# A change to a kernel

A Trainium2 kernel in raw Bass. Each change is traced through the code before it is run; then its result is given, and at the end why.

## The inputs

From the reference program:

~~~python
D_MODEL = 1024
BATCH = 1
SEQ = 512
DEPTH = 2
GRID_W = 64
CTX_LEN = 256
HEAD_DIM = 64
ROPE_BASE = 10000.0
EPS = 1e-6
NEG = -1e30
A_Q_HEADS = D_MODEL // (2 * HEAD_DIM)
A_KV_HEADS = 2
WINDOW = 128
BLOCK = 128
B_DV = 128
B_DK = 64
B_HEADS = D_MODEL // (2 * B_DV)
GATE_RANK = 16
GATE_TAU = 16.0
GLA_CHUNK = 64
C_HEADS = D_MODEL // HEAD_DIM
NA_ROWS = 8
NA_COLS = 16
NA_QCOLS = 16
NA_KCOLS = 32
D_FF = -(-8 * D_MODEL // (3 * 256)) * 256
A_Q = A_Q_HEADS * HEAD_DIM
A_KV = A_KV_HEADS * HEAD_DIM
B_QK = B_HEADS * B_DK
B_V = B_HEADS * B_DV
AB_SIZES = (A_Q, A_KV, A_KV, B_QK, B_QK, B_V, B_V, GATE_RANK, GATE_RANK)
AB_SPLITS = [int(s) for s in np.cumsum(AB_SIZES)[:-1]]
AB_IN = int(sum(AB_SIZES))
AB_OUT = A_Q + B_V
N_EVEN = (DEPTH + 1) // 2
N_ODD = DEPTH // 2
kernel_name = "hybrid_window_gla_natten_dit_block"
_drawn_inputs = setup_inputs
def setup_inputs(seed: int = 0) -> dict:
    key = jax.random.key(seed)
    ks = jax.random.split(key, 24)
    f32 = jnp.float32
    nrm = lambda k, shape, fan_in: jax.random.normal(k, shape, f32) * fan_in ** -0.5
    gain = lambda k, shape: 1.0 + 0.02 * jax.random.normal(k, shape, f32)
    return {
        "x": jax.random.normal(ks[0], (BATCH, SEQ, D_MODEL), f32),
        "c": jax.random.normal(ks[1], (BATCH, D_MODEL), f32),
        "ctx": jax.random.normal(ks[2], (BATCH, CTX_LEN, D_MODEL), f32),
        "c_ctx": jax.random.normal(ks[3], (D_MODEL,), f32),
        "w_mod": 0.5 * nrm(ks[4], (DEPTH, D_MODEL, 6 * D_MODEL), D_MODEL),
        "b_mod": 0.02 * jax.random.normal(ks[5], (DEPTH, 6 * D_MODEL), f32),
        "g_mix_pre": gain(ks[6], (DEPTH, D_MODEL)),
        "g_mix_post": gain(ks[7], (DEPTH, D_MODEL)),
        "g_ffn_pre": gain(ks[8], (DEPTH, D_MODEL)),
        "g_ffn_post": gain(ks[9], (DEPTH, D_MODEL)),
        "w_ffn_in": nrm(ks[10], (DEPTH, D_MODEL, 2 * D_FF), D_MODEL),
        "w_ffn_out": nrm(ks[11], (DEPTH, D_FF, D_MODEL), D_FF),
        "ab_w_in": nrm(ks[12], (N_EVEN, D_MODEL, AB_IN), D_MODEL),
        "ab_w_out": nrm(ks[13], (N_EVEN, AB_OUT, D_MODEL), AB_OUT),
        "a_sink": jax.random.normal(ks[14], (N_EVEN, A_Q_HEADS), f32),
        "gla_gate_f_w": nrm(ks[15], (N_EVEN, GATE_RANK, B_QK), GATE_RANK),
        "gla_gate_f_b": 0.1 * jax.random.normal(ks[16], (N_EVEN, B_QK), f32),
        "gla_gate_b_w": nrm(ks[17], (N_EVEN, GATE_RANK, B_QK), GATE_RANK),
        "gla_gate_b_b": 0.1 * jax.random.normal(ks[18], (N_EVEN, B_QK), f32),
        "gla_norm_g": gain(ks[19], (N_EVEN, B_V)),
        "na_w_in": nrm(ks[20], (N_ODD, D_MODEL, 3 * D_MODEL), D_MODEL),
        "na_w_out": nrm(ks[21], (N_ODD, D_MODEL, D_MODEL), D_MODEL),
        "na_rel_bias": 0.1 * jax.random.normal(ks[22], (N_ODD, C_HEADS, 2 * NA_ROWS - 1, 2 * NA_COLS - 1), f32),
    }
def setup_inputs(seed=0):
    import zlib
    import numpy as np
    out = dict(_drawn_inputs(seed))
    spreads = {}
    factors = {'g_mix_pre': 4.401,
     'g_mix_post': 7.03,
     'g_ffn_pre': 5.18,
     'g_ffn_post': 7.042,
     'a_sink': 64.0,
     'gla_gate_f_b': 5.285,
     'gla_gate_b_b': 6.475,
     'gla_norm_g': 8.0,
     'na_rel_bias': 8.0}
    for name, (base, spread) in spreads.items():
        noise = np.random.default_rng([zlib.crc32(name.encode()), seed]).standard_normal(out[name].shape)
        drawn = base * np.exp(spread * noise) if base else spread * noise
        out[name] = __import__('jax').numpy.asarray(drawn.astype(out[name].dtype))
    for name, factor in factors.items():
        out[name] = (out[name] * factor).astype(out[name].dtype)
    return out
~~~

## The kernel

This version passes the check below. Parts that the changes do not touch are left out, as marked.

~~~python
from contextlib import ExitStack
import numpy as np
import concourse.bass as bass
from concourse import mybir
F32, F32R, BF16 = mybir.dt.float32, mybir.dt.float32r, mybir.dt.bfloat16
ALU, ACT = mybir.AluOpType, mybir.ActivationFunctionType
AX = mybir.AxisListType.X
P = 128
D = 1024
KT = D // P
SEQ, CTX = 512, 256
LT, CT = SEQ // P, CTX // P
NT = LT + CT
TOK = SEQ + CTX
DFF = 2816
FT = DFF // P
FH = FT // 2
# ... lines 18 to 36 left out
VR = AKV + 2 * RANK
def near_runs(t):
    return {0: [(0, 4)], LT - 1: [(2 * t, 2), (2 * t - 2, 2)]}.get(t, [(2 * t, 3), (2 * t - 1, 1)])
def constants():
# ... lines 41 to 53 left out
    col = lambda i: 8 * (i // 64) + i % 8
# ... lines 55 to 64 left out
def weight_units(a):
# ... lines 66 to 73 left out
    def ffn_in(name, l, js):
        begin(name)
        for j in js:
            fm(a["w_ffn_in"][l], [(0, j * P, P)])
            fm(a["w_ffn_in"][l], [(0, DFF + j * P, P)])
    def rows(name, w, ks):
# ... lines 80 to 103 left out
    ffn_in("fi0C", 0, range(FT))
    rows("fo0C", a["w_ffn_out"][0], range(FT))
# ... lines 106 to 110 left out
    for k in range(KT):
        tm(w, k, [(0, 2 * D, D)])
    begin("v1C")
    for k in range(KT):
        tm(w, k, [(0, 2 * D, D)])
    rows("out1L", a["na_w_out"][0], range(KT))
    for half in range(2):
        ffn_in(("fi1L", half), 1, range(FH * half, FH * half + FH))
        rows(("fo1L", half), a["w_ffn_out"][1], range(FH * half, FH * half + FH))
# ... lines 120 to 122 left out
def projection_steps():
    rows = {(0, 0): 3, (0, 1): 3, (1, 0): 2, (1, 1): 2, (2, 0): 2, (2, 1): 2, (3, 0): 2}
    steps, m = {}, 3 * KT
    for at, n in rows.items():
        steps.setdefault(at, []).append(("rows", list(range(m, m + n))))
# ... lines 128 to 142 left out
def modulation_plan(start):
    hooks, before = {}, {}
    def spread(phase, at, first, last, unit_of, lead):
        todo = list(range(first, last))
# ... lines 147 to 152 left out
    half = [start["fi0L", h] for h in range(2)]
    spread(("fi0L", 0), range(3, 11), 5 * KT, 8 * KT, lambda j: half[0] + 2 * j, 5)
    spread(("fi0L", 1), range(1, 9), 8 * KT, 11 * KT, lambda j: half[1] + 2 * j, 5)
# ... lines 156 to 181 left out
def build(nc, a, out):
# ... lines 183 to 194 left out
    for name, n in (("fi0C", 2 * FT), ("fo0C", FT), ("v1C", KT)):
# ... lines 196 to 198 left out
    with ExitStack() as ctx:
        def sb(name, shape, dt=F32, scope=ctx):
            return scope.enter_context(nc.sbuf_tensor(name, shape, dt))
        x_res = sb("x_res", [P, NT, D])
# ... lines 203 to 208 left out
            state = sb("state", [P, 11, 4, P], scope=early)
        with ExitStack() as early:
            sb("before", [P, D], scope=early)
            rel = sb("rel", [P, 2, 8, BIAS_RUN], scope=early)
            on1 = sb("on1", [P, 2 * P], scope=early)
# ... lines 214 to 219 stand in the diff
        junk = sb("junk", [P, D], BF16)
        ident = sb("ident", [P, P])
        near_b = sb("near_b", [P, LT, 2 * P], BF16)
        window_b = sb("window_b", [P, 7 * P], BF16)
        tri = sb("tri", [P, 2, P])
# ... lines 225 to 229 left out
        gate_col = sb("gate_col", [P, 4, 2, KT])
# ... lines 231 to 246 left out
        with ExitStack() as s1:
# ... lines 248 to 264 left out
            with ExitStack() as s2:
                sb("fence1", [P, D], scope=s2)
# ... lines 267 to 274 left out
        with ExitStack() as s1:
            hid_hi = sb("hid_hi", [P, FH * SEQ], F32R, scope=s1)
            hid_lo = sb("hid_lo", [P, FH * SEQ], F32R, scope=s1)
            y_half = sb("y_half", [P, LT, D], scope=s1)
# ... lines 279 to 282 left out
        with ExitStack() as s1:
            c_q = sb("c_q", [P, KT, SEQ], scope=s1)
            c_k = sb("c_k", [P, KT, TOK], scope=s1)
            c_v = sb("c_v", [P, NT, D], scope=s1)
# ... lines 287 to 292 left out
        PS = ctx.enter_context(nc.psum_tensor("ps", [P, 8, 512], F32))
        def ps(bank, lo, hi, p0=0, p1=P):
            return PS[p0:p1].rearrange("p b n -> p (b n)")[:, bank * 512 + lo:bank * 512 + hi]
        def sem(name):
            return ctx.enter_context(nc.semaphore(name))
        landed = [sem(f"w_landed{i}") for i in range(RAW)]
        mod_landed = [sem(f"mod_landed{i}") for i in range(MOD_SPARE + MOD_HOLD)]
        (consts_in, par_in, x_in, gw_zero, gw_in, rel_in, stored) = map(sem, (
            "consts_in", "par_in", "x_in", "gw_zero", "gw_in", "rel_in", "stored"))
        gl_min, gl_av, r_out, r_turned, r_in, rope_in = map(sem, ("gl_min", "gl_av", "r_out", "r_turned", "r_in", "rope_in"))
        ident_in, masks_done, c_zero = sem("ident_in"), sem("masks_done"), sem("c_zero")
        w_lo_dve, mod_used, pre_half = sem("w_lo_dve"), sem("mod_used"), sem("pre_half")
# ... lines 305 to 311 stand in the diff
            "post_y", "post_ssq", "post_ms", "post_rs", "post_n", "post_x"))
        (v_act, v_dve, fe_act, fe_dve, rope_m, rope_done, bo_done, fe1_act) = map(sem, (
            "v_act", "v_dve", "fe_act", "fe_dve", "rope_m", "rope_done", "bo_done", "fe1_act"))
        (ff_silu, ff_full, ff_hi, ff_lo, half_done) = map(sem, ("ff_silu", "ff_full", "ff_hi", "ff_lo", "half_done"))
        at_b, v_mixed = sem("at_b"), sem("v_mixed")
        (at_sa, at_sb, at_r, at_m, at_p, at_ta, at_tb, at_t5, at_ea, at_eb, at_e5, at_o) = map(sem, (
            "at_sa", "at_sb", "at_r", "at_m", "at_p", "at_ta", "at_tb", "at_t5", "at_ea", "at_eb", "at_e5", "at_o"))
        (at_shift, at_sink, at_den, at_rinv, at_rr, at_rc, at_on, at_hi, at_lo) = map(sem, (
            "at_shift", "at_sink", "at_den", "at_rinv", "at_rr", "at_rc", "at_on", "at_hi", "at_lo"))
        (gl_z, gl_abs, gl_exp, gl_ln, gl_la, gl_cum, gl_eq, gl_ek, gl_dec, gl_q, gl_k, gl_kt, gl_ktc) = map(sem, (
            "gl_z", "gl_abs", "gl_exp", "gl_ln", "gl_la", "gl_cum", "gl_eq", "gl_ek", "gl_dec", "gl_q", "gl_k",
            "gl_kt", "gl_ktc"))
        (gl_ds, gl_u, gl_s, gl_att, gl_msk, gl_o, gl_ssq, gl_ms, gl_rs, gl_on, gl_f, gl_full, gl_hi, gl_lo) = map(
            sem, ("gl_ds", "gl_u", "gl_s", "gl_att", "gl_msk", "gl_o", "gl_ssq", "gl_ms", "gl_rs", "gl_on", "gl_f",
                  "gl_full", "gl_hi", "gl_lo"))
        TM = [("v0", 6), ("out0L", 4), ("out0C", 2), (("fo0L", 0), 4), (("fo0L", 1), 4), ("fo0C", 2), ("v1L", 4),
              ("v1C", 2), ("out1L", 4), (("fo1L", 0), 4), (("fo1L", 1), 4)]
# ... lines 329 to 332 left out
        PRE = {"mix0": 0, "ffn0L": 6, "ffn0C": 10, "mix1": 12, "ffn1L": 18}
        POST = {"out0L": 0, "out0C": 4, "fo0L": 6, "fo0C": 10, "out1L": 12, "fo1L": 16}
        FI = {("fi0L", 0): 0, ("fi0L", 1): FH, "fi0C": 2 * FH, ("fi1L", 0): 4 * FH, ("fi1L", 1): 5 * FH}
# ... lines 336 to 357 left out
        def mod_place(m):
# ... lines 359 to 361 left out
            return mod_early[:, n, :] if n < MOD_RING else \
                (gate_b[:, 1, :], xs[:, 0, :], xs[:, 1, :], full[:].rearrange("p k n -> p (k n)"))[n - MOD_RING]
# ... lines 364 to 368 left out
        def mod_load(eng, m):
# ... lines 370 to 373 left out
            eng.dma_start(mod_place(m), a["w_mod"][l, k * P:(k + 1) * P, i * D:(i + 1) * D])\
# ... lines 375 to 377 left out
        for phase in (("fi0L", 0), ("fi0L", 1), "fi0C"):
# ... lines 379 to 383 left out
        def in0_rows(i, half):
            return [m for name, x in in0_steps.get((i, half), ()) if name == "rows" for m in x]
        def row_place(b):
            if b in (3, 4):
                return att_m[:, b % 2, 0:256]
            return gate_b[:, b % 2, 0:256] if b < 3 else mod_row[:, b % 2, :]
# ... lines 390 to 400 left out
        def bcast(ap, n):
            return bass.AP(ap.tensor, ap.offset, [list(x) for x in ap.ap] + [[0, n]])
# ... lines 403 to 417 left out
                return (dst.rearrange("p (b r c) -> p r b c", b=8, c=8), src.rearrange("p (r b c) -> p r b c", b=8, c=8))
            return dst, src
        def rel_load(g, part=0):
            b, r = divmod(part, 8)
            p = 64 * b + 8 * r
# ... lines 423 to 430 stand in the diff
                     "fo0C": (pre_lo, PRE["mix1"] + LT)}
        def post_place(name, i):
            return x_res[:, LT + i % 2, :] if name in ("out1L", "fo1L") else full[:].rearrange("p k n -> p (k n)")
        def post_add(eng, name, i, t):
            eng.wait_ge(post_n, POST[name] + i + 1)
            eng.tensor_tensor(x_res[:, t, :], x_res[:, t, :], post_place(name, i), ALU.add).then_inc(post_x, 1)
        posts_before = {"mix0": 0, "ffn0L": 4, "ffn0C": 6, "ffn1L": 0}
        PRE_MOD = {"mix0": (0, 0), "ffn0L": (3, 1), "ffn0C": (3, 1), "mix1": (6, 2), "ffn1L": (9, 3)}
        def pre_bank(name, n):
            if name == "ffn1L":
                return 2 * (n - PRE[name])
            return {"mix0": 2, "ffn0L": 0}.get(name, 4) + 2 * (n % 2)
        def tm_bank(name, i):
            return {"out0L": (4, 6, 0, 2), "out0C": (4, 6), "v1C": (4, 6)}.get(name, (0, 2, 4, 6))[i]
        def free_full(eng, name, i):
# ... lines 446 to 450 left out
            if name == "ffn1L":
# ... lines 452 to 464 left out
        def _(sync):
            sync.dma_start(ident[:], a["k_ident"]).then_inc(ident_in, 16)
# ... lines 467 to 516 left out
            for t in L_TILES:
                sync.wait_ge(post_x, POST["fo1L"] + t + 1)
# ... lines 519 to 521 left out
        def _(pool):
# ... lines 523 to 536 left out
            def pre(name, i):
                n = PRE[name] + i
                root(ssq_pre[:, n:n + 1], ms_pre[:, n:n + 1], rs_pre[:, n:n + 1], D, n, pre_ssq, pre_ms, pre_rs)
# ... lines 540 to 548 left out
            pool.wait_ge(w_used, sp("out0L"))
# ... lines 550 to 557 left out
            for i in range(LT):
                post("out0L", i)
                if i == 2:
                    pre("ffn0L", 0)
                    feed(sp("out0C") + 1)
            feed(sp("out0C") + 2)
            for i in range(1, LT):
                pre("ffn0L", i)
                feed(sp("out0C") + i + 2)
            feed(sp(("fi0L", 0)) + RING - 1)
            for i in range(CT):
                post("out0C", i)
# ... lines 570 to 572 left out
            for j in range(LT + 1):
                if j < LT:
                    post("fo0L", j)
                    post_add(pool, "fo0L", j, j)
# ... lines 577 to 579 left out
            for i in range(CT):
                post("fo0C", i)
# ... lines 582 to 587 left out
            for p, (t, g, f) in enumerate(PAIRS[1]):
                if p % 2 == 0 and 0 < p <= 2 * RING:
                    feed(sp("out1L") + p // 2 - 1)
                if p == 0:
                    pool.wait_ge(rel_in, 16 * 32)
                for x in range(2):
# ... lines 594 to 596 left out
                    for first, n in near_runs(t):
                        top = BIAS_RUN - 1 - 8 * (first - 2 * t + 2)
                        run = rel[:, g, 7 - (2 * f + x), top:top + 1]
                        run = bass.AP(run.tensor, run.offset, [list(run.ap[0]), [-8, n], [-BIAS_ROW, 8], [-1, 8]])
# ... lines 601 to 604 left out
                if p < 4:
# ... lines 606 to 608 left out
                    u, rows = (2, 0, 3, 1)[p], slice(0, 64) if p % 2 == 0 else slice(64, P)
                    pool.wait_ge(at_b, 2 * (p + 1))
                    pool.tensor_copy(v_mix[rows, p // 2, :], c_v[rows, u, :]).then_inc(v_mixed, 1)
                    pool.wait_ge(v_mixed, p + 1)
            feed(sp("out1L") + 7)
            for i in range(LT):
                post("out1L", i)
                if i:
                    pre("ffn1L", i - 1)
            feed(sp(("fi1L", 0)))
            pre("ffn1L", LT - 1)
            feed(sp(("fi1L", 0)) + 1)
            feed(sp(("fo1L", 1)) + FH - 1)
            for i in range(LT):
                post("fo1L", i)
        @block.scalar
        def _(act):
# ... lines 626 to 632 left out
            def feed(s):
                while fed[0] <= min(s, n_units - 1):
# ... lines 635 to 639 left out
                    act.activation(w_hi[:, u % RING, 0:width], w_raw[:, u % RAW, 0:width],
                                   ACT.Copy).then_inc(w_hi_done, 1)
                    fed[0] += 1
            def mod_copy(b):
                act.wait_ge(mod_used, KT * (b + 1))
                if b >= 2:
                    act.wait_ge(mod_turned, b - 1)
                act.activation(row_place(b), ps(mod_bank(b), 0, 256), ACT.Copy).then_inc(mod_copied, 1)
# ... lines 648 to 651 left out
            def pre_high(name, i, tiles):
                n, t = PRE[name] + i, tiles[i]
                lc, (b, j) = int(t >= LT), PRE_MOD[name]
                act.wait_ge(pre_tr, n + 1)
                free_full(act, name, i)
                act.wait_ge(mod_der, 2 * j + 1)
                act.wait_ge(mod_done, b + 1)
                for k in range(KT // 2):
                    last = act.activation(*turned(name, t, k, n), ACT.Identity, bias=mod_col[:, b, lc, k:k + 1], scale=pre_a[:, j, lc, k:k + 1])
# ... lines 661 to 663 left out
                act.activation(tile_of(h_hi, name, t), full_tile(name, t), ACT.Copy).then_inc(pre_hi, 1)
            def post_square(name, i, k_units=None):
                n = POST[name] + i
                if k_units is None:
                    act.wait_ge(post_y, n_y[name] + i + 1)
                    src = y_half[:, i, :]
                else:
# ... lines 671 to 682 stand in the diff
                    f = f0 + j
                    feed(s + 2 * j + RING - 1)
                    act.wait_ge(w_used, s + 2 * j + 1)
                    if f >= 2:
                        act.wait_ge(ff_full, f - 1)
                    act.activation(silu_g[:, f % 2, 0:width], ps(2 * (f % 2), 0, width), ACT.Silu)\
                        .then_inc(ff_silu, 1)
                    feed(s + 2 * j + RING)
                    act.wait_ge(ff_full, f + 1)
                    act.activation(hid_hi[:, j * width:(j + 1) * width], hid_f[:, f % 2, 0:width], ACT.Copy)\
                        .then_inc(ff_hi, 1)
                    feed(s + 2 * j + RING + 1)
                    if hooks and j in hooks:
                        hooks[j]()
                    for m in mod_next.get((name, j), ()):
                        mod_load(act, m)
            def attention(layer, meanwhile):
                pairs, q0, c0 = PAIRS[layer], PAIR0[layer], CHUNK0[layer]
                prob = (prob0, prob1)[layer]
                def evacuate(p):
# ... lines 703 to 706 left out
                    act.activation(turned_probs(layer, p)[:, 0, 0:m], ps(4, 0, m), ACT.Copy).then_inc(at_ea, 1)
                    if s_cols(layer, p) > m:
                        act.wait_ge(at_t5, fifths(layer, p))
                        act.activation(turned_probs(layer, p)[:, :, m:m + P],
                                       ps(4, 0, 2 * P).rearrange("p (x n) -> p x n", x=2), ACT.Copy).then_inc(at_e5, 1)
# ... lines 712 to 719 left out
                def inverse_rows(c):
# ... lines 721 to 723 left out
                    act.activation(mixed_out(layer), ps(6 + (c0 + c) % 2, 2 * P, 4 * P), ACT.Copy).then_inc(at_rc, 1)
                def high(c):
# ... lines 726 to 728 left out
                    if layer == 0:
                        act.activation(h_hi[:, f:f + 2, t * P:(t + 1) * P], src, ACT.Copy).then_inc(at_hi, 1)
                        return
                    for i in range(2):
                        dst, order = group_out(layer, t, g, f + i)
                        last = act.activation(dst(h_hi), order(src[:, i]), ACT.Copy)
# ... lines 735 to 764 left out
            mod_copy(0)
            mod_copy(1)
# ... lines 767 to 771 left out
            for t in range(NT):
                wait_tm(act, "v0", t, KT)
                act.activation(b_v[:, t, :], ps(t, 0, BV), ACT.Copy).then_inc(v_act, 1)
            mod_copy(2)
            def in0_unit(i):
                act.wait_ge(w_used, sp("in0") + i + 1)
                lat, con = ps(2 * (i % 2), 0, SEQ), ps(2 * (i % 2) + 1, 0, CTX)
                if i >= 8:
                    dst = a_k if i == 8 else a_q[:, i - 9]
                    act.activation(dst[:, SEQ:], con, ACT.Copy).then_inc(fe_act, 1)
                    return
                if i < 2:
                    dst, fn, scale = b_k[:, i], ACT.Copy, 1.0
                    if i == 0:
                        act.wait_ge(masks_done, 1)
                elif i < 4:
                    dst, fn, scale = b_q[:, i - 2], ACT.Copy, SCALE
# ... lines 789 to 798 left out
            def gla_square(t):
                act.wait_ge(gl_o, t + 1)
# ... lines 801 to 803 left out
            for i in range(13):
                feed(sp("in0") + i + 2)
                if i == 1:
# ... lines 807 to 812 left out
                    mod_copy(3)
# ... lines 814 to 817 left out
                if i == 3:
                    mod_copy(4)
# ... lines 820 to 823 left out
                in0_unit(i)
                if i == 1:
                    gla_decay(0)
                    gla_decay(1)
                if i == 2:
# ... lines 829 to 836 stand in the diff
                if i == 2:
                    feed(sp("out0C") + 1)
                    pre_square("ffn0L", 0, L_TILES, (post_x, POST["out0L"] + 1))
            feed(sp("out0C") + 2)
            for i in range(1, LT):
                pre_square("ffn0L", i, L_TILES, (post_x, POST["out0L"] + i + 1))
                feed(sp("out0C") + i + 2)
            for i in range(LT):
                pre_high("ffn0L", i, L_TILES)
                feed(sp("out0C") + i + 6)
            feed(sp(("fi0L", 0)) + RING - 1)
            for i in range(CT):
                post_square("out0C", i, KT)
            for i in range(CT):
# ... lines 851 to 859 stand in the diff
                                      pre_square("mix1", i - 1, L_TILES, (post_x, POST["fo0L"] + i)) if i else None))
                     for j in range(LT + 1)}
# ... lines 862 to 867 stand in the diff
            for i in range(CT):
                pre_square("mix1", LT + i, range(NT), (post_x, POST["fo0C"] + i + 1))
            feed(sp("qk1") + RING - 1)
            for i in range(16):
                s = sp("qk1") + i
# ... lines 873 to 877 left out
                if KT <= i < KT + 4:
                    for part in range(8 * (i - KT), 8 * (i - KT) + 8):
                        act.dma_start(*rel_load(part // 16, part % 16)).then_inc(rel_in, 16)
                if i < KT:
                    act.activation(c_q[:, i, :], ps(bank, 0, SEQ), ACT.Copy, scale=SCALE).then_inc(fe1_act, 1)
# ... lines 883 to 892 stand in the diff
                    act.activation(c_v[:, t, :], ps(tm_bank(name, i), 0, D), ACT.Copy).then_inc(v_act, 1)
                feed(sp(name) + KT + RING - 1)
            feed(sp("v1C") + 1)
            layer1_values("v1L", L_TILES)
            feed(sp("v1C") + 7)
            attention(1, lambda: layer1_values("v1C", C_TILES))
            feed(sp("out1L") + 7)
            for i in range(LT):
                post_square("out1L", i, KT)
                if i:
                    pre_square("ffn1L", i - 1, L_TILES, (post_x, POST["out1L"] + i))
            pre_high("ffn1L", 0, L_TILES)
            feed(sp(("fi1L", 0)))
            pre_square("ffn1L", 3, L_TILES, (post_x, POST["out1L"] + 4))
            pre_high("ffn1L", 1, L_TILES)
# ... lines 908 to 914 stand in the diff
            for i in range(LT):
                post_square("fo1L", i)
        @block.vector
        def _(dve):
            def pre_scale(name, i, tiles):
# ... lines 920 to 925 left out
            def pre_modulate(name, i, tiles):
                n, lc, (b, j) = PRE[name] + i, int(tiles[i] >= LT), PRE_MOD[name]
                dve.wait_ge(pre_tr, n + 1)
                free_full(dve, name, i)
                dve.wait_ge(mod_der, 2 * j + 1)
                dve.wait_ge(mod_done, b + 1)
                for k in range(KT // 2, KT):
                    last = dve.tensor_scalar(*turned(name, tiles[i], k, n), pre_a[:, j, lc, k:k + 1], mod_col[:, b, lc, k:k + 1], ALU.mult, ALU.add)
# ... lines 934 to 943 left out
                    pre_modulate(name, i, tiles)
                    if 2 <= i + 2 < len(tiles):
                        pre_scale(name, i + 2, tiles)
                    pre_low(name, i, tiles)
            def post_norm(name, i, t, k_units=None):
# ... lines 949 to 955 stand in the diff
                    dve.wait_ge(*full_free[name])
                dve.scalar_tensor_tensor(post_place(name, i), src, rs_post[:, n:n + 1], gate_b[:, lc, :], ALU.mult,
                                         ALU.mult).then_inc(post_n, 1)
                if name != "fo0L":
                    post_add(dve, name, i, t)
            def take_half(name, k_units):
                for i in range(LT):
                    wait_tm(dve, name, i, k_units)
                    dve.tensor_copy(y_half[:, i, :], ps(2 * i, 0, D)).then_inc(half_done, 1)
            def add_half(name, short, i, k_units):
                wait_tm(dve, name, i, k_units)
                dve.wait_ge(half_done, LT * (1 + (short == "fo1L")))
                dve.tensor_tensor(y_half[:, i, :], y_half[:, i, :], ps(2 * i, 0, D), ALU.add).then_inc(post_y, 1)
            def modulation(b):
# ... lines 970 to 972 left out
                bias = bass.AP(bias.tensor, bias.offset, [list(bias.ap[0]), [0, 2], [1, KT]])
                rows = ps(column_bank(b), 0, 256).rearrange("p (j g v) -> p v g j", j=2, g=4)[:, 0:2]
                dve.tensor_tensor(mod_col[:, b].rearrange("p v (g j) -> p v g j", j=2), rows,
# ... lines 976 to 981 left out
                gain = bass.AP(gain.tensor, gain.offset, [list(gain.ap[0]), [0, 2], [1, KT]])
                dve.wait_ge(mod_done, b + 1)
                if i in (1, 4):
                    dve.scalar_tensor_tensor(pre_a[:, 2 * l + which], mod_col[:, b], 1.0, gain, ALU.add,
                                             ALU.mult).then_inc(mod_der, 1)
                else:
                    dve.tensor_tensor(gate_col[:, 2 * l + which], mod_col[:, b], gain, ALU.mult).then_inc(mod_der, 1)
# ... lines 989 to 994 left out
            def ffn_in(name, n_js, width, hooks=None):
                s, f0 = sp(name), FI[name]
                for j in range(n_js):
                    f = f0 + j
                    dve.wait_ge(w_used, s + 2 * j + 2)
                    dve.wait_ge(ff_silu, f + 1)
                    if f >= 2:
                        dve.wait_ge(ff_lo, f - 1)
                    dve.tensor_tensor(hid_f[:, f % 2, 0:width], silu_g[:, f % 2, 0:width],
                                      ps(2 * (f % 2) + 1, 0, width), ALU.mult).then_inc(ff_full, 1)
                    if by_dve[s]:
                        feed(s + 2 * j + 1 + RING)
                    dve.wait_ge(ff_hi, f + 1)
                    dve.tensor_tensor(hid_lo[:, j * width:(j + 1) * width], hid_f[:, f % 2, 0:width],
                                      hid_hi[:, j * width:(j + 1) * width].bitcast(F32), ALU.subtract)\
                        .then_inc(ff_lo, 1)
                    if hooks and j in hooks:
                        hooks[j]()
                    if by_dve[s]:
                        feed(s + 2 * j + 2 + RING)
            def attention(layer):
# ... lines 1016 to 1050 left out
                def shift(c):
# ... lines 1052 to 1054 left out
                    heads = bass.AP(heads.tensor, heads.offset, [list(heads.ap[0]), [1, 2], [4, 2]])
# ... lines 1056 to 1119 left out
            rows = [ps(6 + b, 0, 3 * VR).rearrange("p (t n) -> p t n", t=3) for b in range(2)]
            for b in range(2):
                dve.tensor_copy(r_tok[:, 3 * b:3 * b + 3, :], rows[b][:, :, AKV:VR]).then_inc(r_out, 1)
            for b in range(2):
                dve.tensor_copy(a_v[:, 3 * b:3 * b + 3, :], rows[b][:, :, 0:AKV]).then_inc(v_dve, 1)
# ... lines 1125 to 1301 left out
            for i in range(LT):
                add_half(("fo1L", 1), "fo1L", i, FH)
                if i:
                    post_norm("fo1L", i - 1, i - 1)
            post_norm("fo1L", LT - 1, LT - 1)
        @block.tensor
        def _(pe):
            readers = {}
            def claim(*banks):
                for b in banks:
                    for s, v in readers.pop(b, ()):
                        pe.wait_ge(s, v)
            def read_by(banks, *who):
                for b in banks:
                    readers[b] = who
# ... lines 1317 to 1381 left out
            def modulation_rows(todo):
                for m in todo:
                    b, k = divmod(m, KT)
                    bank = mod_bank(b)
                    if k == 0:
                        claim(bank)
# ... lines 1388 to 1393 left out
                    if k == KT - 1:
                        read_by((bank,), (mod_copied, b + 1))
            def modulation_columns(b):
                bank = column_bank(b)
                claim(bank)
                pe.wait_ge(mod_copied, b + 1)
                for j in range(2):
                    mm = pe.transpose(ps(bank, j * P, (j + 1) * P), row_place(b)[:, j * P:(j + 1) * P], ident[:])
                mm.then_inc(mod_turned, 1)
                read_by((bank,), (mod_done, b + 1))
            def pre_turn(name, tiles):
                for i in tiles:
                    n = PRE[name] + i
                    b = pre_bank(name, n)
                    claim(b, b + 1)
                    pe.wait_ge(pre_xs, n + 1)
                    for k in range(KT):
# ... lines 1411 to 1427 stand in the diff
                    f = f0 + j
                    if j == 0 and halves:
                        for half in range(2):
                            pe.wait_ge(pre_lo, PRE[halves] + (half + 1) * LT // 2)
                            for up in range(2):
                                bank = 2 * (f % 2) + up
                                if half == 0:
                                    claim(bank)
                                at, n = half * width // 2, width // 2
                                fm_unit(s + up, [(ps(bank, at, at + n), col0 + at, n)], half == 1)
                                read_by((bank,), (ff_full, f + 1) if up else (ff_silu, f + 1))
                        continue
                    for up in range(2):
                        bank = 2 * (f % 2) + up
                        claim(bank)
                        fm_unit(s + 2 * j + up, [(ps(bank, 0, width), col0, width)])
                        read_by((bank,), (ff_full, f + 1) if up else (ff_silu, f + 1))
                    if hooks and j in hooks:
                        hooks[j]()
                    modulation_rows(mod_hooks.get((name, j), ()))
# ... lines 1448 to 1453 left out
            def attention(layer, start):
                pairs, q0, c0 = PAIRS[layer], PAIR0[layer], CHUNK0[layer]
                prob = (prob0, prob1)[layer]
                def scores(p):
# ... lines 1458 to 1460 left out
                    claim(*banks[0], *banks[1])
                    runs = [key_runs(layer, t, x) for x in range(2)]
                    for i in range(len(runs[0])):
                        for x in range(2):
                            rows = slice(64 * x, 64 * x + 64)
                            if layer == 0:
                                q, kk = a_q[rows, f, t * P:(t + 1) * P], a_k[rows]
                            else:
                                q, kk = c_q[rows, 4 * g + f, t * P:(t + 1) * P], c_k[rows, 4 * g + f]
                            at, col, width = runs[x][i]
                            mm = pe.matmul(ps(scores_bank(layer, p, x), at, at + width), q, kk[:, col:col + width],
# ... lines 1472 to 1474 left out
                    for x in range(2):
                        read_by(banks[x], (at_r, 2 * (q0 + p) + x + 1))
# ... lines 1477 to 1482 left out
                def turns(p):
                    n = s_cols(layer, p) // P
                    for x in range(2):
                        pe.wait_ge(at_p, 2 * (q0 + p) + x + 1)
                        claim(4 + x)
                        for j in range(min(n, 4)):
                            mm = pe.transpose(ps(4 + x, j * P, (j + 1) * P), probs(p, x, j), ident[:])
                        (mm.then_inc(at_ta, 1) if x == 0 else mm.then_inc(at_tb, 1))
                    read_by((4,), (at_ea, q0 + p + 1))
                    read_by((5,), (at_eb, q0 + p + 1))
                    if n > 4:
                        claim(4)
                        for x in range(2):
                            mm = pe.transpose(ps(4, x * P, (x + 1) * P), probs(p, x, 4), ident[:])
                        mm.then_inc(at_t5, 1)
                        read_by((4,), (at_e5, fifths(layer, p)))
# ... lines 1499 to 1507 left out
                def values(p):
                    t, g, f = pairs[p]
                    bank, at = 6 + (c0 + p // 2) % 2, P * (p % 2)
                    if p % 2 == 0:
                        claim(bank)
# ... lines 1513 to 1526 left out
                def norms(c):
                    bank = 6 + (c0 + c) % 2
                    pe.wait_ge(at_rinv, c0 + c + 1)
                    for i in range(2):
                        for x in range(2):
                            r = sm[:, (c0 + c) % 2, 3, 2 * i + x:2 * i + x + 1]
                            mm = pe.matmul(ps(bank, (2 + i) * P, (3 + i) * P, 64 * x, 64 * x + 64),
                                           bass.AP(r.tensor, r.offset, [list(r.ap[0]), [0, 64]]), ident[:],
# ... lines 1535 to 1552 left out
            pe.transpose(ps(6, 0, 96), par_rows[0:96, 0, :], ident[0:96, 0:96]).then_inc(par_turned, 1)
            pe.transpose(ps(7, 0, 84), par_rows[0:84, 1, :], ident[0:84, 0:84]).then_inc(par_turned, 1)
# ... lines 1555 to 1570 left out
            for t in range(NT):
                read_by((t,), (v_act, t + 1))
            read_by((6, 7), (v_dve, 2))
            pe.wait_ge(r_out, 2)
            claim(2, 6)
            for t in range(NT):
                mm = pe.matmul(ps(*(6, t * P, (t + 1) * P) if t < LT else (2, (t - LT) * P, (t - LT + 1) * P), 0, 32),
                               r_tok[:, t, :], ident[:], start=True, stop=True)
            mm.then_inc(r_turned, 1)
            read_by((2, 6), (r_in, 1))
            modulation_rows(range(2 * KT, 3 * KT))
            def gla_z(n):
                bank, t = 4 + n % 2, GLA_TILES[n]
                claim(bank)
# ... lines 1585 to 1588 left out
                read_by((bank,), (gl_abs, n + 1))
            def gla_cum(n):
                bank = (4, 5, 4, 5, 6, 4)[n]
                claim(bank)
# ... lines 1593 to 1597 left out
                read_by((bank,), (gl_ek, n + 1))
            def gla_keys(n):
                bank, t = (5, 6, 4, 5, 6, 4)[n], GLA_TILES[n]
                claim(bank)
                pe.wait_ge(gl_k, n + 1)
                for m in range(4):
                    mm = pe.transpose(ps(bank, m * P, (m + 1) * P), kg[:, m, t * P:(t + 1) * P], ident[:])
                mm.then_inc(gl_kt, 1)
                read_by((bank,), (gl_ktc, n + 1))
            def gla_change(i):
                claim(4 + i % 2, 6 + i % 2)
                if i == 0:
                    pe.wait_ge(gl_ktc, NT)
                for hh in range(2):
                    for m in range(4):
                        bank = 4 + 2 * (m // 2) + i % 2
                        chunk = (f_order, b_order)[m // 2][i]
                        t, rows = chunk // 2, slice(64 * (chunk % 2), 64 * (chunk % 2) + 64)
                        head = 2 * (m % 2) + hh
                        mm = pe.matmul(ps(bank, (m % 2) * P, (m % 2 + 1) * P, 64 * hh, 64 * hh + 64),
                                       kg_t[rows, t, m * P + 64 * hh:m * P + 64 * hh + 64],
                                       b_v[rows, t, head * P:(head + 1) * P], start=True, stop=True)
                mm.then_inc(gl_ds, 1)
                read_by((4 + i % 2, 6 + i % 2), (gl_u, i + 1))
            def gla_scores(t):
                claim(4, 5)
# ... lines 1624 to 1626 left out
                for d in range(2):
                    for h in range(4):
                        m, rows = 2 * d + h // 2, slice(64 * (h % 2), 64 * (h % 2) + 64)
                        mm = pe.matmul(ps(4 + h % 2, (2 * d + h // 2) * P, (2 * d + h // 2 + 1) * P), kg[rows, m, cols],
                                       qg[rows, m, cols], start=True, stop=True)
                mm.then_inc(gl_att, 1)
                read_by((4, 5), (gl_msk, t + 1))
            def gla_out(t):
                claim(6, 7)
# ... lines 1636 to 1644 left out
                for d in range(2):
                    for half in range(2):
                        chunk = 2 * t + half
                        i = (f_order, b_order)[d].index(chunk)
                        for h in range(4) if i else ():
                            m, rows = 2 * d + h // 2, slice(64 * (h % 2), 64 * (h % 2) + 64)
                            mm = pe.matmul(ps(6 + h % 2, (h // 2) * P, (h // 2 + 1) * P, 64 * half, 64 * half + 64),
                                           qg[rows, m, chunk * CH:(chunk + 1) * CH], state[rows, i - 1, m, :],
                                           start=False, stop=d == 1, skip_group_check=True)
                mm.then_inc(gl_o, 1)
                read_by((6, 7), (gl_on, t + 1))
            def gla_turn(t):
                pe.wait_ge(gl_on, t + 1)
                claim(4)
                for h in range(4):
                    mm = pe.transpose(ps(4, h * P, (h + 1) * P), gla_on[:, t % 2, h * P:(h + 1) * P], ident[:])
                mm.then_inc(gl_f, 1)
                read_by((4,), (gl_full, t + 1))
            gla = {"z": gla_z, "cum": gla_cum, "kt": gla_keys, "ds": gla_change, "scores": gla_scores, "out": gla_out,
                   "turn": gla_turn, "rows": modulation_rows, "columns": modulation_columns}
# ... lines 1665 to 1669 left out
            for i in range(13):
                bl = 2 * (i % 2)
                claim(bl, bl + 1)
                fm_unit(sp("in0") + i, [(ps(bl, 0, SEQ), 0, SEQ), (ps(bl + 1, 0, CTX), SEQ, CTX)],
                        middle=lambda: in0_step(i, 0))
                read_by((bl, bl + 1), (fe_act, i + 1), *([(fe_dve, i - 7)] if i >= 8 else []))
# ... lines 1676 to 1682 stand in the diff
            tm_product("out0L", KT, h_act, L_TILES, two_halves("out0L"), tail=2)
            for i in range(LT):
                b = tm_bank("out0L", i)
                read_by((b, b + 1), (post_n, POST["out0L"] + i + 1))
            tm_product("out0C", KT, h_act, C_TILES, two_halves("out0C"), before=lambda i: claim(4 + 2 * i, 5 + 2 * i),
                       after=lambda k: pre_turn("ffn0L", [OUT0_TURNS[k]]) if k in OUT0_TURNS else None)
            for i in range(CT):
                read_by((4 + 2 * i, 5 + 2 * i), (post_n, POST["out0C"] + i + 1))
            ffn_in(("fi0L", 0), FH, 0, SEQ, {1: lambda: pre_turn("ffn0C", range(CT)),
                                             6: lambda: modulation_columns(5), 9: lambda: modulation_columns(6)},
                   "ffn0L")
            claim(*range(8))
# ... lines 1695 to 1701 stand in the diff
            ffn_out(("fo0L", 1), ("fi0L", 1), FH, L_TILES, SEQ, 0, tail=2)
            for i in range(LT):
                read_by((2 * i, 2 * i + 1), (post_y, i + 1))
            hooks = {6: lambda: modulation_columns(11)}
            hooks |= {7 + 2 * i: (lambda i=i: pre_turn("mix1", [i])) for i in range(LT)}
            ffn_in("fi0C", FT, SEQ, CTX, hooks)
            claim(0, 1, 2, 3)
            ffn_out("fo0C", "fi0C", FT, C_TILES, CTX, LT)
            for i in range(CT):
                read_by((2 * i, 2 * i + 1), (post_n, POST["fo0C"] + i + 1))
            pe.wait_ge(pre_lo, PRE["mix1"] + LT)
            for i in range(16):
                bank = qk_bank(i)
                if i < KT:
                    claim(bank)
                    outs = [(ps(bank, 0, SEQ), 0, SEQ)]
                else:
                    claim(bank, bank + 1)
                    pe.wait_ge(pre_lo, PRE["mix1"] + NT)
                    outs = [(ps(bank, 0, SEQ), 0, SEQ), (ps(bank + 1, 0, CTX), SEQ, CTX)]
                fm_unit(sp("qk1") + i, outs)
# ... lines 1723 to 1729 stand in the diff
                read_by((2 * i, 2 * i + 1), (v_act, NT + i + 1))
            pe.wait_ge(fe1_act, 16)
            def context_values(first_scores):
                claim(4, 5, 6, 7)
                tm_product("v1C", KT, h_act, C_TILES, two_halves("v1C"),
                           after=lambda k: first_scores() if k == 5 else None)
                for i in range(CT):
                    read_by((4 + 2 * i, 5 + 2 * i), (v_act, NT + LT + i + 1))
            attention(1, context_values)
            claim(*range(8))
            pe.wait_ge(at_lo, ALL_CHUNKS)
            for i in range(LT):
                read_by((2 * i, 2 * i + 1), (post_n, POST["out1L"] + i + 1))
# ... lines 1743 to 1749 stand in the diff
                read_by((2 * i, 2 * i + 1), (half_done, LT + i + 1))
            ffn_in(("fi1L", 1), FH, 0, SEQ)
            claim(*range(8))
            ffn_out(("fo1L", 1), ("fi1L", 1), FH, L_TILES, SEQ, 0, tail=RING)
INPUTS = ["x", "c", "ctx", "c_ctx", "w_mod", "b_mod", "g_mix_pre", "g_mix_post", "g_ffn_pre", "g_ffn_post", "w_ffn_in",
          "w_ffn_out", "ab_w_in", "ab_w_out", "a_sink", "gla_gate_f_w", "gla_gate_f_b", "gla_gate_b_w",
          "gla_gate_b_b", "gla_norm_g", "na_w_in", "na_w_out"]
def kernel(**inputs):
# ... lines 1758 to 1763 left out
    handles = {name: nc.dram_tensor(f"in_{name}", v.shape, mybir.dt.from_np(v.dtype), kind="ExternalInput").ap()
               for name, v in arrays.items()}
    out = nc.dram_tensor("out_y", (1, SEQ, D), F32, kind="ExternalOutput").ap()
# ... lines 1767 to 1769 left out
~~~

## The check

Each version is built for the chip and then run in the instruction-level simulator with its race detector on. The run must end, and the outputs must be finite and agree with the reference within bounds. A version can fail by a data race, a semaphore race, a deadlock, NaN or inf, wrong values, a read of memory that it has not written, or a refusal by the build. The simulator fills memory that was never written with NaN and refuses most reads of bytes that still belong to an earlier tile.

## Change 1, to the kernel above

~~~diff
--- before.py
+++ after.py
@@ -214,6 +214,7 @@
         with ExitStack() as early:
             sb("before_r", [P, 5 * D], scope=early)
             r_tok = sb("r_tok", [P, NT, 2 * RANK], scope=early)
+        gate_rows = nc.dram_tensor("gate_rows", (4, 2, D), F32).ap()
         gate_b = sb("gate_b", [P, 2, D])
         xs = sb("xs", [P, 2, D])
         full = sb("full", [P, KT, P])
@@ -305,7 +306,7 @@
         (w_hi_done, w_lo_done, w_used, tm_done) = map(sem, ("w_hi_done", "w_lo_done", "w_used", "tm_done"))
         (small_done, par_turned, par_done, c_done) = map(sem, ("small_done", "par_turned", "par_done", "c_done"))
         (mod_copied, mod_turned, mod_done, mod_der) = map(sem, ("mod_copied", "mod_turned", "mod_done", "mod_der"))
-        (gb_ready, gb_done) = map(sem, ("gb_ready", "gb_done"))
+        (gate_out, gate_in) = map(sem, ("gate_out", "gate_in"))
         (pre_ssq, pre_ms, pre_rs, pre_xs, pre_tr, pre_full, pre_hi, pre_lo) = map(sem, (
             "pre_ssq", "pre_ms", "pre_rs", "pre_xs", "pre_tr", "pre_full", "pre_hi", "pre_lo"))
         (post_y, post_ssq, post_ms, post_rs, post_n, post_x) = map(sem, (
@@ -423,8 +424,8 @@
             first = BIAS_PAD + (8 * g + 7) * BIAS_HEAD + (7 - r) * BIAS_ROW - 1 - 8 * b
             first = 2 * BIAS_PAD + 16 * BIAS_HEAD - 1 - (first + BIAS_RUN - 1)
             return rel[p:p + 8, g], bass.AP(a["rel_rev"].tensor, first, [[1, 8], [BIAS_HEAD, 8], [1, BIAS_RUN]])
-        gb_base, gb_after = [0, 2, 4, 5], [0, 6, 12, 16]
-        gb_need = {"out0L": (1, 2), "out0C": (1, 2), "fo0L": (3, 4), "fo0C": (3, 4), "out1L": (5, 5), "fo1L": (6, 6)}
+        gb_after = [0, 6, 12, 16]
+        gb_need = {"out0L": 1, "out0C": 1, "fo0L": 2, "fo0C": 2, "out1L": 3, "fo1L": 4}
         tm_name = {"out0L": "out0L", "out0C": "out0C", "fo0C": "fo0C", "out1L": "out1L"}
         n_y = {"fo0L": 0, "fo1L": LT}
         full_free = {"out0L": (at_lo, CHUNK0[1]), "out0C": (pre_lo, PRE["ffn0C"]), "fo0L": (pre_lo, PRE["mix1"]),
@@ -671,12 +672,18 @@
                     wait_tm(act, tm_name[name], i, k_units)
                     src = ps(tm_bank(name, i), 0, D)
                 square(src, ssq_post[:, n:n + 1], post_ssq, n + 1)
-            def gate_rows(b, n_lc):
-                for lc in range(n_lc):
-                    act.wait_ge(gb_ready, gb_base[b] + lc + 1)
-                    if gb_after[b]:
-                        act.wait_ge(post_n, gb_after[b])
-                    act.activation(gate_b[:, lc, :], ps(4 + 2 * lc, 0, D), ACT.Copy).then_inc(gb_done, 1)
+            def gate_store(j):
+                act.wait_ge(mod_der, 2 * j + 2)
+                act.dma_start(gate_rows[j].rearrange("v (k p) -> p v k", p=P), gate_col[:, j]).then_inc(gate_out, 16)
+            def gate_load(j):
+                act.wait_ge(gate_out, 16 * (j + 1))
+                if gb_after[j]:
+                    act.wait_ge(post_n, gb_after[j])
+                else:
+                    act.wait_ge(gl_o, NT)
+                rows = gate_rows[j]
+                act.dma_start(gate_b[:], bass.AP(rows.tensor, rows.offset, [[0, P], [D, 2], [1, D]]))\
+                    .then_inc(gate_in, 16)
             def ffn_in(name, n_js, width, hooks=None):
                 s, f0 = sp(name), FI[name]
                 for j in range(n_js):
@@ -829,8 +836,10 @@
                     gla_decay(5)
                 for m in in0_later.get((i, 1), ()):
                     mod_load(act, m)
+                if i == 4:
+                    gate_store(0)
+            gate_load(0)
             attention(0, lambda: None)
-            gate_rows(0, 2)
             feed(sp("out0C"))
             for i in range(LT):
                 post_square("out0L", i, KT)
@@ -851,9 +860,9 @@
                 pre_square("ffn0C", i, C_TILES, (post_x, POST["out0C"] + i + 1))
             ffn_in(("fi0L", 0), FH, SEQ,
                    {1: lambda: [pre_high("ffn0C", i, C_TILES) for i in range(CT)], 5: lambda: mod_copy(5),
-                    8: lambda: mod_copy(6), 10: lambda: mod_copy(7)})
+                    8: lambda: [mod_copy(6), gate_store(1)], 10: lambda: [mod_copy(7), gate_load(1)]})
             feed(sp(("fi0L", 1)) + RING - 1)
-            ffn_in(("fi0L", 1), FH, SEQ, {0: lambda: gate_rows(1, 2), 4: lambda: mod_copy(8), 7: lambda: mod_copy(9),
+            ffn_in(("fi0L", 1), FH, SEQ, {4: lambda: mod_copy(8), 7: lambda: mod_copy(9),
                                           9: lambda: mod_copy(10)})
             feed(sp("fi0C") + RING - 1)
             hooks = {j: (lambda i=j: (post_square("fo0L", i) if i < LT else None,
@@ -862,6 +871,8 @@
             hooks |= {8 + 2 * j: (lambda i=j: pre_high("mix1", i, L_TILES)) for j in range(LT)}
             hooks[5] = lambda: mod_copy(11)
             ffn_in("fi0C", FT, CTX, hooks)
+            gate_store(2)
+            gate_store(3)
             feed(sp("qk1") + 1)
             for i in range(CT):
                 post_square("fo0C", i, FT)
@@ -883,10 +894,11 @@
                     if i == 4:
                         for t in C_TILES:
                             pre_high("mix1", t, range(NT))
+                    if i == 6:
+                        gate_load(2)
                 else:
                     act.activation(c_k[:, i - KT, 0:SEQ], ps(bank, 0, SEQ), ACT.Copy)
                     act.activation(c_k[:, i - KT, SEQ:], ps(bank + 1, 0, CTX), ACT.Copy).then_inc(fe1_act, 1)
-            gate_rows(2, 1)
             def layer1_values(name, tiles):
                 for i, t in enumerate(tiles):
                     wait_tm(act, name, i, KT)
@@ -908,7 +920,7 @@
             feed(sp(("fi1L", 0)) + 1)
             pre_high("ffn1L", 2, L_TILES)
             pre_high("ffn1L", 3, L_TILES)
-            ffn_in(("fi1L", 0), FH, SEQ, {4: lambda: gate_rows(3, 1)})
+            ffn_in(("fi1L", 0), FH, SEQ, {4: lambda: gate_load(3)})
             feed(sp(("fi1L", 1)) + RING - 1)
             ffn_in(("fi1L", 1), FH, SEQ)
             feed(sp(("fo1L", 1)) + FH - 1)
@@ -949,7 +961,7 @@
                 n, lc = POST[name] + i, int(t >= LT)
                 src = ps(tm_bank(name, i), 0, D) if k_units else y_half[:, i, :]
                 dve.wait_ge(post_rs, n + 1)
-                dve.wait_ge(gb_done, gb_need[name][lc])
+                dve.wait_ge(gate_in, 16 * gb_need[name])
                 if n:
                     dve.wait_ge(post_x, n)
                 if name in full_free:
@@ -1411,17 +1423,6 @@
                         mm = pe.transpose(ps(b, k * P, (k + 1) * P), xs[:, n % 2, k * P:(k + 1) * P], ident[:])
                     mm.then_inc(pre_tr, 1)
                     read_by((b, b + 1), (pre_full, n + 1), (pre_half, n + 1))
-            def gate_rows(j, n_lc):
-                pe.wait_ge(mod_der, 2 * j + 2)
-                for lc in range(n_lc):
-                    claim(4 + 2 * lc, 5 + 2 * lc)
-                    for k in range(KT):
-                        col = gate_col[:, j, lc, k:k + 1]
-                        mm = pe.matmul(ps(4 + 2 * lc, k * P, (k + 1) * P),
-                                       bass.AP(col.tensor, col.offset, [list(col.ap[0]), [0, P]]), ident[:],
-                                       start=True, stop=True)
-                    mm.then_inc(gb_ready, 1)
-                    read_by((4 + 2 * lc, 5 + 2 * lc), (gb_done, gb_base[j] + lc + 1))
             def ffn_in(name, n_js, col0, width, hooks=None, halves=None):
                 s, f0 = sp(name), FI[name]
                 for j in range(n_js):
@@ -1676,7 +1677,6 @@
                 in0_step(i, 1)
             pe.wait_ge(rope_done, 5)
             attention(0, lambda first: first())
-            gate_rows(0, 2)
             claim(*range(8))
             pe.wait_ge(gl_lo, NT)
             pe.wait_ge(at_lo, CHUNK0[1])
@@ -1695,7 +1695,7 @@
             ffn_out(("fo0L", 0), ("fi0L", 0), FH, L_TILES, SEQ, 0, tail=2)
             for i in range(LT):
                 read_by((2 * i, 2 * i + 1), (half_done, i + 1))
-            ffn_in(("fi0L", 1), FH, 0, SEQ, {0: lambda: gate_rows(1, 2), 1: lambda: modulation_columns(7),
+            ffn_in(("fi0L", 1), FH, 0, SEQ, {1: lambda: modulation_columns(7),
                                              5: lambda: modulation_columns(8), 8: lambda: modulation_columns(9),
                                              10: lambda: modulation_columns(10)})
             claim(*range(8))
@@ -1723,7 +1723,6 @@
                 read_by((bank,) if i < KT else (bank, bank + 1), (fe1_act, i + 1))
                 if i == 3:
                     pre_turn("mix1", C_TILES)
-            gate_rows(2, 1)
             claim(*range(8))
             tm_product("v1L", KT, h_act, L_TILES, two_halves("v1L"), tail=2)
             for i in range(LT):
@@ -1743,7 +1742,7 @@
             tm_product("out1L", KT, h_act, L_TILES, two_halves("out1L"), tail=RING,
                        between=lambda i, k: pre_turn("ffn1L", [0]) if (i, k) == (LT - 1, KT - RING) else None)
             pre_turn("ffn1L", range(1, LT))
-            ffn_in(("fi1L", 0), FH, 0, SEQ, {4: lambda: gate_rows(3, 1)}, "ffn1L")
+            ffn_in(("fi1L", 0), FH, 0, SEQ, None, "ffn1L")
             claim(*range(8))
             ffn_out(("fo1L", 0), ("fi1L", 0), FH, L_TILES, SEQ, 0, tail=2)
             for i in range(LT):
~~~

### Trace

1. The hunks, in order.
- A DRAM tensor `gate_rows`, shape (4, 2, 1024) F32, is added.
- `gb_ready` and `gb_done` become `gate_out` and `gate_in`.
- `gb_base` goes, and `gb_need` becomes one count per name: 1, 2, 3 or 4.
- ScalarE's PSUM-to-`gate_b` copy becomes `gate_store(j)` (`gate_col[:, j]` to DRAM, `gate_out` +16) and `gate_load(j)` (DRAM to `gate_b`, `gate_in` +16).
- Store 0 sits at in0 i=4, and load 0 sits before `attention(0)`.
- Store 1 is in hook 8 of `("fi0L", 0)` and load 1 in hook 10. The old hook 0 of `("fi0L", 1)` goes.
- Stores 2 and 3 follow `fi0C`.
- Load 2 is at qk1 i=6.
- Load 3 is in hook 4 of `("fi1L", 0)`.
- VectorE's `post_norm` waits on `gate_in`.
- TensorE's `gate_rows` and its four calls go, with their claims of banks 4 to 7.

2. Shapes. `gate_col` is [P, 4, 2, KT], so `gate_col[:, j]` is [128, 2, 8]. The destination `gate_rows[j].rearrange("v (k p) -> p v k", p=P)` has steps [1,128], [1024,2], [128,8]. Partition p, version v, column k goes to v*1024 + k*128 + p. The old matmul put column k of partition p at k*128 + p, so the order is the same. The load reads [[0,128],[1024,2],[1,1024]] from offset j*2048, which fills [128, 2, 1024], the shape of `gate_b`. The largest index is 3*2048 + 2047 = 8191, inside 8192 elements. The repetition is in the source, which the Trainium skill allows; the destination names each element once.

3. Descriptor count. The store's last dim has step 128, so it takes one descriptor per element: 2048 over 16 engines is 128 each, plus completion, against 65,535. It is slow but legal. Neither operand is in PSUM, dtypes match, and ScalarE's queue already issues `act.dma_start` for `rel_load`.

4. Could a store read an unfinished `gate_col`? `act.wait_ge(mod_der, 2 * j + 2)` gives 2, 4, 6, 8. `modulation` raises `mod_der` once per scale block and once per gate block, so pairs are complete at those values. Closed.

5. Does load 0 overwrite a `gate_b` still in use? `row_place(b)` uses it for b<3, and `mod_place` uses `gate_b[:, 1, :]` as a spare. The projection rows run from m=24 over 3+3+2+2+2+2+2=16 values, up to 39, by step (3, 0). TensorE reads these places in program order. `act.wait_ge(gl_o, NT)` waits for the sixth `gla_out`, whose matmul completes after the earlier matmuls. The exact step table is left out, so whether `gla_out(5)` lies after step (3, 0) cannot be read directly; its place at the end of the GLA chain makes it likely.

6. Can that wait block ScalarE? `gla_square(t)` already waits `gl_o, t + 1`, and TensorE runs its in0 steps before `attention(0)`. The calls are in left-out lines; the printed ones show no cycle.

7. Later overwrites of `gate_b`. Load 1 waits `post_n` 6, load 2 waits 12, load 3 waits 16. These are all norms through out0C, fo0C and out1L, so the previous VectorE readers have finished. Load 1 in hook 10 of `("fi0L", 0)` needs the two out0C norms; their squares are issued before that `ffn_in`. Load 2 at i=6 comes after fo0C squares and after the context `pre_high` at i=4. Load 3 follows out1L. No deadlock shows here.

8. Store 1 in hook 8 needs `mod_der` 4. ScalarE supplies block 5 in hook 5 and TensorE turns it in hook 6. VectorE's hook for it is left out. After `fi0C`, block 11 has been copied in hook 5 and turned in hook 6, so `mod_der` 8 is attainable.

9. Removed TensorE code. Its waits were `mod_der` and the claims on 4..7. After the `attention(0)`, qk1 and `("fi0L", 0)` calls there follow `claim(*range(8))` or the individual claims of `modulation_columns`. `readers` keeps any unclaimed entry until then, for instance `half_done` on banks 4..7. `fi1L` likewise ends in `claim(*range(8))`. The PSUM ordering closes.

10. `gate_in` counts. Load 1 starts after `post_n` 6, which VectorE reaches only after seeing `gate_in` 16. Load 2 starts after norms that saw 32, and load 3 after norms that saw 48. Only one load is ever in flight, so waits for 16, 32, 48 and 64 each have one meaning.

11. Are `gate_out` counts equally unambiguous? Load 0 waits 16 on ScalarE before store 1 is issued. Load 1 waits 32 before store 2. Those two close. Then the code reads
`gate_store(2)`
`gate_store(3)`
with only `act.wait_ge(mod_der, 8)` between them. That wait says nothing about completion of store 2. From 32, both DMAs may be in flight, each posting 16, towards 64.

12. Load 2 runs `act.wait_ge(gate_out, 16 * (j + 1))`, that is 48. Eight increments from store 2 and eight from store 3 give 48 while half of store 2's engines are still writing. The Trainium skill's DMA page warns of just this: two DMAs in flight on one semaphore let the wait for the first pass on increments of the second, and completion is not FIFO per issuing engine.

13. Does something between order them indirectly? Of the lines between, the post squares, the qk1 evacuations and `pre_high` wait on compute semaphores or on `w_used`. Nothing printed there waits `gate_out`. The qk1 distance makes both stores probably finished in time, but time is no ordering. Load 3 waits 64, which only both stores together reach, so it is sound. The surrounding code keeps one semaphore per slot for `landed` and `mod_landed`, while `rel_in` is waited only at its total 16*32.

14. Consequence for data. The same ambiguity leaves load 2's read of `gate_rows[2]` unordered with store 2's write. The root is the wait on 48, which store 3's increments can meet, so the semaphore race is the form expected first. Values would probably be right in a simulated run.

15. Ranking: the ambiguous `gate_out` wait holds on every schedule as a missing order. The unseen items (the step table, VectorE's hook for block 5, any builder objection to the strided store) are only possible. The forecast is a semaphore race on `gate_out`, between stores 2 and 3 and load 2's wait for 48.

Verdict before the run: it fails with a semaphore race (chance of passing: 14 in 100).

### Result

The version was refused by the build.

~~~text
ValueError: Your last dimension for gate_rows ap.ap=[[1, 128], [128, 16]] isn't contiguous! This results in O(n) DMAs for 1 element each. Fix or silence with `dma_start(..., allow_slow_non_contiguous=True)` or `with nc.allow_non_contiguous_dma(reason=...)`, which add [1, 1] padding
  line 1766, in kernel: build(nc, handles, out)
  line 625, in build: @block.scalar
  line 840, in _: gate_store(0)
  line 677, in gate_store: act.dma_start(gate_rows[j].rearrange("v (k p) -> p v k", p=P), gate_col[:, j]).then_inc(gate_out, 16)
~~~

## Trying a fix

The build refuses `gate_store(0)`: its DRAM pattern `[[1, 128], [128, 16]]` puts partition p at step 1 and the 2*8 merged (v, k) columns at step 128, so the last dimension gives one-element runs. The change's rearranged store set this off; step 3 called it slow but legal. Storing p-major would only move the stride to the load. The repair must transpose on chip: one 16-row matmul against `ident` gives contiguous 128-element rows. Bank 4 at the old `gate_rows` places keeps a claim order that passed. `gate_b[0:16, 0, 0:128]` stages the rows without new SBUF, so copy, store and load must run together once `gate_b` is free. All four stores share the slip. This also ends the two stores in flight of steps 11 and 12.

~~~diff
--- before.py
+++ after.py
@@ -307,5 +307,5 @@
         (small_done, par_turned, par_done, c_done) = map(sem, ("small_done", "par_turned", "par_done", "c_done"))
         (mod_copied, mod_turned, mod_done, mod_der) = map(sem, ("mod_copied", "mod_turned", "mod_done", "mod_der"))
-        (gate_out, gate_in) = map(sem, ("gate_out", "gate_in"))
+        (gate_out, gate_in, gate_turned, gate_copied) = map(sem, ("gate_out", "gate_in", "gate_turned", "gate_copied"))
         (pre_ssq, pre_ms, pre_rs, pre_xs, pre_tr, pre_full, pre_hi, pre_lo) = map(sem, (
             "pre_ssq", "pre_ms", "pre_rs", "pre_xs", "pre_tr", "pre_full", "pre_hi", "pre_lo"))
@@ -673,14 +673,14 @@
                     src = ps(tm_bank(name, i), 0, D)
                 square(src, ssq_post[:, n:n + 1], post_ssq, n + 1)
-            def gate_store(j):
-                act.wait_ge(mod_der, 2 * j + 2)
-                act.dma_start(gate_rows[j].rearrange("v (k p) -> p v k", p=P), gate_col[:, j]).then_inc(gate_out, 16)
             def gate_load(j):
-                act.wait_ge(gate_out, 16 * (j + 1))
+                act.wait_ge(gate_turned, j + 1)
                 if gb_after[j]:
                     act.wait_ge(post_n, gb_after[j])
-                else:
-                    act.wait_ge(gl_o, NT)
+                staged = gate_b[0:2 * KT, 0, 0:P]
+                act.activation(staged, ps(4, 0, P, 0, 2 * KT), ACT.Copy).then_inc(gate_copied, 1)
+                act.wait_ge(gate_copied, j + 1)
                 rows = gate_rows[j]
+                act.dma_start(bass.AP(rows.tensor, rows.offset, [[P, 2 * KT], [1, P]]), staged).then_inc(gate_out, 16)
+                act.wait_ge(gate_out, 16 * (j + 1))
                 act.dma_start(gate_b[:], bass.AP(rows.tensor, rows.offset, [[0, P], [D, 2], [1, D]]))\
                     .then_inc(gate_in, 16)
@@ -837,8 +837,6 @@
                 for m in in0_later.get((i, 1), ()):
                     mod_load(act, m)
-                if i == 4:
-                    gate_store(0)
+            attention(0, lambda: None)
             gate_load(0)
-            attention(0, lambda: None)
             feed(sp("out0C"))
             for i in range(LT):
@@ -861,7 +859,7 @@
             ffn_in(("fi0L", 0), FH, SEQ,
                    {1: lambda: [pre_high("ffn0C", i, C_TILES) for i in range(CT)], 5: lambda: mod_copy(5),
-                    8: lambda: [mod_copy(6), gate_store(1)], 10: lambda: [mod_copy(7), gate_load(1)]})
+                    8: lambda: mod_copy(6), 10: lambda: mod_copy(7)})
             feed(sp(("fi0L", 1)) + RING - 1)
-            ffn_in(("fi0L", 1), FH, SEQ, {4: lambda: mod_copy(8), 7: lambda: mod_copy(9),
+            ffn_in(("fi0L", 1), FH, SEQ, {0: lambda: gate_load(1), 4: lambda: mod_copy(8), 7: lambda: mod_copy(9),
                                           9: lambda: mod_copy(10)})
             feed(sp("fi0C") + RING - 1)
@@ -872,6 +870,4 @@
             hooks[5] = lambda: mod_copy(11)
             ffn_in("fi0C", FT, CTX, hooks)
-            gate_store(2)
-            gate_store(3)
             feed(sp("qk1") + 1)
             for i in range(CT):
@@ -895,9 +891,8 @@
                         for t in C_TILES:
                             pre_high("mix1", t, range(NT))
-                    if i == 6:
-                        gate_load(2)
                 else:
                     act.activation(c_k[:, i - KT, 0:SEQ], ps(bank, 0, SEQ), ACT.Copy)
                     act.activation(c_k[:, i - KT, SEQ:], ps(bank + 1, 0, CTX), ACT.Copy).then_inc(fe1_act, 1)
+            gate_load(2)
             def layer1_values(name, tiles):
                 for i, t in enumerate(tiles):
@@ -1424,4 +1419,10 @@
                     mm.then_inc(pre_tr, 1)
                     read_by((b, b + 1), (pre_full, n + 1), (pre_half, n + 1))
+            def gate_turn(j):
+                pe.wait_ge(mod_der, 2 * j + 2)
+                claim(4)
+                pe.matmul(ps(4, 0, P, 0, 2 * KT), gate_col[:, j].rearrange("p v k -> p (v k)"), ident[:],
+                          start=True, stop=True).then_inc(gate_turned, 1)
+                read_by((4,), (gate_copied, j + 1))
             def ffn_in(name, n_js, col0, width, hooks=None, halves=None):
                 s, f0 = sp(name), FI[name]
@@ -1678,4 +1679,5 @@
             pe.wait_ge(rope_done, 5)
             attention(0, lambda first: first())
+            gate_turn(0)
             claim(*range(8))
             pe.wait_ge(gl_lo, NT)
@@ -1696,5 +1698,5 @@
             for i in range(LT):
                 read_by((2 * i, 2 * i + 1), (half_done, i + 1))
-            ffn_in(("fi0L", 1), FH, 0, SEQ, {1: lambda: modulation_columns(7),
+            ffn_in(("fi0L", 1), FH, 0, SEQ, {0: lambda: gate_turn(1), 1: lambda: modulation_columns(7),
                                              5: lambda: modulation_columns(8), 8: lambda: modulation_columns(9),
                                              10: lambda: modulation_columns(10)})
@@ -1724,4 +1726,5 @@
                 if i == 3:
                     pre_turn("mix1", C_TILES)
+            gate_turn(2)
             claim(*range(8))
             tm_product("v1L", KT, h_act, L_TILES, two_halves("v1L"), tail=2)
@@ -1743,5 +1746,5 @@
                        between=lambda i, k: pre_turn("ffn1L", [0]) if (i, k) == (LT - 1, KT - RING) else None)
             pre_turn("ffn1L", range(1, LT))
-            ffn_in(("fi1L", 0), FH, 0, SEQ, None, "ffn1L")
+            ffn_in(("fi1L", 0), FH, 0, SEQ, {4: lambda: gate_turn(3)}, "ffn1L")
             claim(*range(8))
             ffn_out(("fo1L", 0), ("fi1L", 0), FH, L_TILES, SEQ, 0, tail=2)
~~~

Every store becomes 16 rows of 128 contiguous elements, and every load reads contiguous rows of 1024. Row v*8 + k lands at v*1024 + k*128, as `gate_b` needs. Each copy waits for `gate_turned` and the last readers of `gate_b`; each load follows its own store's full count. New risks are two more semaphores, a 16-column matmul and left-out bank users. The placements repeat those of the passing kernel, so these weigh little. Chance of passing: 86 in 100.

The patched version failed with a data race.

~~~text
RaceCondition: Single-core race (core 0)
READ(rel) without proper synchronization with prior op WRITE(gate_b) that updates gate_in to 48, but this READ only waited on gate_in >= 32. The prior op is SDMA packets on HWDGE queue of Activation (qActDynamicHW) engines 0,1,2,3,4,5,6,7,8,9,10,11,12,13,14,15 (#96 on engine 0).
Prior Instruction I-3724 : ACT DMACopy wait:S[gate_out]>=48 out=[dt.float32@gate_b_set:[[2048, 128], [1, 2048]]] in=[dt.float32@gate_rows_set+4096:[[0, 128], [1, 2048]]] queue=qActDynamicHW mode=Copy oob_is_err=True cce_op=AluOpType.bypass single_packet=False ant_dge_precooked=True  update:S[gate_in]+=16
Current Instruction I-1580 :  PL TensorTensor wait:S[at_r]>=51 out=[dt.float32@bias_m_set:[[768, 128], [1, 256]]] in=[dt.float32@rel_set+1043:[[4240, 128], [-8, 4], [-31, 8], [-1, 8]], dt.bfloat16@near_b_set:[[1024, 128], [1, 256]]] op=AluOpType.add  update:S[at_b]++1
~~~

### A second try, on top of the first

The first fault is gone: the build accepts the transposed stores, and a second fault that it hid now shows. The write is load 2, `gate_rows_set+4096` into 2048 elements per partition of `gate_b`, raising `gate_in` to 48. The read is GpSimd's bias add from `rel`, which has seen only 32. `before` takes D elements in a closed scope and `rel` follows it, while `gate_b` starts where that scope began, so `gate_b[:, 1, :]` likely shares bytes with `rel`. The old calls `gate_rows(2, 1)` and `gate_rows(3, 1)` wrote version 0 only; the change's single `[D, 2]` load dropped that limit. By then `rel_load` has been issued, so a wait on GpSimd would only order lost bias rows. Loads 2 and 3 must write one version, all that `out1L` and `fo1L` use.

~~~diff
--- before.py
+++ after.py
@@ -683,5 +683,6 @@
                 act.dma_start(bass.AP(rows.tensor, rows.offset, [[P, 2 * KT], [1, P]]), staged).then_inc(gate_out, 16)
                 act.wait_ge(gate_out, 16 * (j + 1))
-                act.dma_start(gate_b[:], bass.AP(rows.tensor, rows.offset, [[0, P], [D, 2], [1, D]]))\
+                n_lc = 2 if j < 2 else 1
+                act.dma_start(gate_b[:, 0:n_lc, :], bass.AP(rows.tensor, rows.offset, [[0, P], [D, n_lc], [1, D]]))\
                     .then_inc(gate_in, 16)
             def ffn_in(name, n_js, width, hooks=None):
~~~

Loads 2 and 3 now stop after `gate_b[:, 0, :]`, the bytes of the unread `before`, exactly as the old copies did. Staging also stays in version 0, so nothing touches `rel`. Loads 0 and 1 still write both versions, at places where the passing kernel did. Counts on `gate_in` stay at 16 per load. What remains is a later overlap in left-out lines, or a value fault that this stop hid; both look small. Chance of passing: 88 in 100.

The patched version passed the check.

The run confirms that the build takes the transposed stores and that narrowing the loads removes the reported race; the patched version was not run on a chip. It cures both faults, but the first try's "The repair must transpose on chip" is too strong: the message itself names `allow_slow_non_contiguous=True`, which permits a strided store. The patch gives up the early stores and the loads' new places, and brings back four small matmuls and bank 4. No run tested the joined store and load of one `j`, or load 3's narrowing, alone. Stores 2 and 3 still write a second version that no load reads.

## Why change 1 failed

The refusal rests on the builder's rule as the message puts it: in a raw Bass kernel like this one, the last dimension of a DMA pattern must be contiguous unless a slow transfer is explicitly allowed. Before the change no DMA carried the gates. TensorE spread them into PSUM and ScalarE copied them out.

The second fault has its own rule: tensors of a closed scope can share bytes with later ones, so a write must leave out bytes still in use or be ordered against their other accesses. The old copies for `j` of 2 and 3 took one version, which kept them off the bytes of `rel`.

On a chip. The build refuses this version, so no program exists and nothing reaches a chip.

The trace in hindsight. Step 3 went wrong. It found the last dimension's step of 128 and the one descriptor per element, then wrote "It is slow but legal". It tested only the 65,535 limit, PSUM, dtypes and the queue, and assumed that the builder accepts a strided last dimension without a flag. The precedent named there, `rel_load`, ends in `[1, BIAS_RUN]`, which is contiguous, so it says nothing for this form. Step 15 then ranked a builder objection as "only possible", although a refusal comes before any run.

Step 9 names the wrong phase: the removed call `gate_rows(1, 2)` stood in hook 0 of `("fi0L", 1)`, not in `("fi0L", 0)`. No fault shown here turns on that.

Steps 11 to 14 name another fault: `gate_load(2)` waits for 48 while stores 2 and 3 may both be in flight. By the skill page's increment rule the ambiguity is real in the printed code; whether the race detector would report it was not run. The patched version does not have it, since each load waits for its own store before the next store is issued.

Steps 5 and 7 looked only at the users of `gate_b` by that name. The dropped arguments `gate_rows(2, 1)` and `gate_rows(3, 1)` stand in the diff, and a load of both versions writes bytes that `rel` shares. In the failing version load 2 is issued before `rel_load`, and no printed line makes `rel_load` wait for it, so that order is missing there too.

To carry over. When a change to a raw Bass kernel adds a `dma_start` through a rearranged DRAM view, fold its dimensions and read the last step; if it is above 1 and nothing explicitly allows a slow transfer, expect a refusal before considering any ordering fault. Then compare the bytes that it writes with those of the code it replaces, and look for tensors of closed scopes among the extra ones.
